# A change to a kernel

A Trainium2 kernel in Tile. Each change is traced through the code before it is run; then its result is given, and at the end why.

## The inputs

From the reference program:

~~~python
D_MODEL = 1024
BATCH = 1
SEQ = 512
DEPTH = 2
GRID_W = 64
D_FF = 2816
N_AB = (DEPTH + 1) // 2
N_C = DEPTH // 2
D_POOL = D_MODEL // 2
POOL_WINDOWS = (2, 4, 8, 16)
N_POOL_GROUPS = len(POOL_WINDOWS)
POOL_GROUP = D_POOL // N_POOL_GROUPS
D_SSM = D_MODEL - D_POOL
SSM_GROUP = 16
N_SSM_GROUPS = D_SSM // SSM_GROUP
SSM_STATE = 64
N_HEADS = 16
HEAD_DIM = D_MODEL // N_HEADS
D_ATTN = N_HEADS * HEAD_DIM
MAX_KH = 8
KW = 16
RMS_EPS = 1e-6
DT_MIN = 1e-3
DT_MAX = 1e-1
A_RE_MAX = -1e-4
kernel_name = 'hybrid_pool_s5_natten_macaron'
F32 = jnp.float32
_first_inputs = setup_inputs
_narrow_inputs = setup_inputs
~~~

The reference program's inputs, by name, type and shape:

~~~text
x: float32 [1, 512, 1024]
norm_g: float32 [2, 6, 1024]
ffn_w_gate: float32 [2, 2, 1024, 2816]
ffn_w_up: float32 [2, 2, 1024, 2816]
ffn_w_down: float32 [2, 2, 2816, 1024]
ab_w_in: float32 [1, 1024, 1024]
pool_w: float32 [1, 4, 128, 128]
pool_scale: float32 [1, 512]
ssm_A_re: float32 [1, 2, 32, 64]
ssm_A_im: float32 [1, 2, 32, 64]
ssm_log_dt: float32 [1, 2, 32]
ssm_B_re: float32 [1, 2, 32, 64, 16]
ssm_B_im: float32 [1, 2, 32, 64, 16]
ssm_C_re: float32 [1, 2, 32, 16, 64]
ssm_C_im: float32 [1, 2, 32, 16, 64]
ssm_D: float32 [1, 512]
ssm_w_glu: float32 [1, 512, 512]
ssm_b_glu: float32 [1, 512]
ab_w_out: float32 [1, 1024, 1024]
na_w_qkv: float32 [1, 1024, 3072]
na_rpb: float32 [1, 16, 15, 31]
na_w_out: float32 [1, 1024, 1024]
~~~

## The kernel

This version passes the check below. Parts that the changes do not touch are left out, as marked.

~~~python
from contextlib import ExitStack
from itertools import zip_longest
import concourse.bass as bass
import concourse.tile as tile
from concourse import mybir
from concourse._compat import with_exitstack
F32 = mybir.dt.float32
F32R = mybir.dt.float32r
BF16 = mybir.dt.bfloat16
I32 = mybir.dt.int32
AF = mybir.ActivationFunctionType
ALU = mybir.AluOpType
AX = mybir.AxisListType
PSUM = bass.MemoryType.PSUM
P = 128
D = 1024
KT = D // P
SEQ = 512
TT = SEQ // P
HALF = 512
NF = 22
NTAIL = 8
SSM_STEPS = (2, 2, 2, 2, 2, 2, 2, 2, 2, 2, 2, 2, 2, 2, 2, 2, 2)
N_PLAIN = (16, 2)
FAST_MUL = lambda nc: nc.gpsimd
FAST_S4 = lambda nc: nc.gpsimd
FIRST_LEAD = 7
SSM_UNITS = 6
SSM_FIRST = (0, 1, 2)
HEAD_SCALE = 0.125
ROUND = 12582912.0
TWO_PI = (6.28125, 0.0019350051879882812, 3.019915981956753e-07)
SIN_C = (1.0 / 6227020800, -1.0 / 39916800, 1.0 / 362880, -1.0 / 5040, 1.0 / 120, -1.0 / 6)
COS_C = (1.0 / 20922789888000, -1.0 / 87178291200, 1.0 / 479001600, -1.0 / 3628800, 1.0 / 40320, -1.0 / 720,
         1.0 / 24, -0.5)
EPS = 1e-6
RSQRT_MAGIC = 1597463007.0
RSQRT_C = (1.0, -0.49999804, 0.37499923, -0.31405616, 0.27450607)
class Weights:
    BUFS = {"w_raw": 2, "w_u": 2}
# ... lines 41 to 54 left out
    def _load(self, tag=None):
# ... lines 56 to 58 left out
        t = pool.tile([P, n], F32, tag=tag, bufs=self.BUFS[tag], name=tag)
# ... lines 60 to 69 left out
    def _free(self, z, kind):
        tag = z.pop(kind + "_live", None)
        if tag:
            self.live[tag] -= 1
    def _raw(self, kind, z):
        while kind not in z:
            self._load()
        return z[kind]
    def sums(self, z):
        if "s" in z:
            return
        g, u = self._raw("raw", z), self._raw("u", z)
        tt = self.nc.vector.tensor_tensor
        z["s"] = s = self.fast.tile([P, 1024], F32, tag="w_s", bufs=1, name="w_s")
        blocks = lambda x: x.rearrange("p (b n) -> p b n", n=HALF)
        tt(out=u[:, HALF:1024], in0=u[:, :HALF], in1=u[:, 1024:], op=ALU.add)
        tt(out=blocks(s), in0=g[:, :HALF].unsqueeze(1).broadcast_to([P, 2, HALF]), in1=blocks(u)[:, :2],
           op=ALU.subtract)
        FAST_S4(self.nc).tensor_tensor(out=u[:, :HALF], in0=g[:, HALF:], in1=s[:, HALF:], op=ALU.add)
    def source(self, kind, z):
        if kind in "pg":
            return self._raw("raw", z)
        return {"s": lambda: z["s"], "u": lambda: z["u"][:, HALF:], "h": lambda: z["u"][:, :HALF]}[kind]()
    def hi(self):
        kind, z = self.tiles[self.n_hi]
        src = self.source(kind, z)
        n = src.shape[-1]
        hi, lo = (self.pool.tile([P, 1024], F32R, tag=t, bufs=self.n_split, name=t) for t in ("w_hi", "w_lo"))
        step = n if kind == "p" else HALF
        for k in range(0, n, step):
            self.nc.scalar.copy(hi[:, k:k + step], src[:, k:k + step])
        self.hi_lo[self.n_hi] = (hi, lo)
        self.n_hi += 1
    def lo(self, engine=None):
        kind, z = self.tiles[self.split]
        src = self.source(kind, z)
# ... lines 106 to 108 left out
        hi, lo = self.hi_lo[self.split]
# ... lines 110 to 115 left out
    def fill(self, n, lo_engine=None):
        while self.split < min(self.used + n, len(self.tiles)):
            if self.fast is None and self.tiles[self.split][0] != "p":
                break
            if self.n_hi == self.split:
                self.hi()
            self.lo(lo_engine)
            self.load_ahead()
    def load_ahead(self):
        while self.loaded < len(self.loads):
            tag = "w_" + self.loads[self.loaded][0]
            if self.live[tag] == self.BUFS[tag] or tag == "w_u" and self.fast is None:
                break
            self._load()
    def take(self):
        i = self.taken
        if self.split <= i:
            self.fill(i + 1 - self.used)
        assert i < self.used + self.n_split
        self.taken += 1
        return self.hi_lo.pop(i)
    def done(self, n=1, fill=True):
        self.used += n
        if fill:
            self.fill(self.n_split - 1)
class Builder:
    def __init__(self, tc, ins, out):
        self.tc, self.nc, self.ins, self.out = tc, tc.nc, ins, out
    def mm3(self, ps, a, b, start, stop):
        mm = self.nc.tensor.matmul
        mm(ps, a[0], b[0], start=start, stop=False)
        mm(ps, a[0], b[1], start=False, stop=False)
        mm(ps, a[1], b[0], start=False, stop=stop)
    def bank(self, name):
        tag, bufs, n = self.psum_tags.get(name, ("ps", 8, 512))
        return self.psum.tile([P, n], F32, tag=tag, bufs=bufs, name=name)
    def new_psum(self, *halves, **tags):
        if self.psum is not None:
            self.psum.release()
        self.psum = self.tc.alloc_tile_pool(name="psum", space=PSUM, reuse_waits="tile")
        self.psum_tags = {n: (n, *b) if isinstance(b, tuple) else (n, b, 512) for n, b in tags.items()}
        for names in halves:
            self.psum_tags.update({n: (names[0], 4, 512) for n in names})
    def small(self, name, n=2):
        return self.base.tile([P, n], F32, tag="small_" + name, bufs=2, name=name)
    def rsqrt(self, v):
        *_, r = self.rsqrt_steps(v)
        return r
    def rsqrt_steps(self, v):
        V = self.nc.vector
# ... lines 166 to 182 left out
    def load_gpost(self, layer, k):
        self.gpost = self.base.tile([P, D], F32, tag="gpost", bufs=1, name="gpost")
        self.nc.sync.dma_start(self.gpost, self.ins["norm_g"][layer, k].partition_broadcast(P))
    def sumsq(self, out, src, scale, pool):
        junk = pool.tile([P, D], BF16, tag="junk", bufs=1, name="junk")
        self.nc.scalar.activation(out=junk[:, :src.shape[-1]], in_=src, func=AF.Square, scale=scale, accum_out=out)
    def chain_begin(self, pool, scale):
        self.c_pool, self.c_scale = pool, 1.0 / (32.0 * scale)
        self.c_eps = EPS / (scale * scale)
        self.fg = pool.tile([P, TT, D], F32, name="fg")
        self.c_ss = {}
    def post_pair(self, pair, half, ps):
        sl = slice(half * HALF, (half + 1) * HALF)
        ss = self.c_ss[pair, half] = self.small("ss%d" % half)
        for i in range(2):
            self.sumsq(ss[:, i:i + 1], ps[2 * pair + i], self.c_scale, self.c_pool)
            t = 2 * pair + 1 - i
            self.nc.vector.tensor_tensor(out=self.fg[:, t, sl], in0=ps[t], in1=self.gpost[:, sl], op=ALU.mult)
    def post_tile(self, t, half, ps, later=False):
        sl = slice(half * HALF, (half + 1) * HALF)
        if (t // 2, half) not in self.c_ss:
            self.c_ss[t // 2, half] = self.small("ss%d" % half)
        self.sumsq(self.c_ss[t // 2, half][:, t % 2:t % 2 + 1], ps[t], self.c_scale, self.c_pool)
        fg = lambda: self.nc.vector.tensor_tensor(out=self.fg[:, t, sl], in0=ps[t], in1=self.gpost[:, sl],
                                                  op=ALU.mult)
        if later:
            return fg
        fg()
    def residual(self, ts, parts=1):
        V = self.nc.vector
# ... lines 213 to 223 left out
    def h_sumsq(self, pool, pair):
        s = self.small("ss_h")
        for i in range(2):
            self.sumsq(s[:, i:i + 1], self.h[:, 2 * pair + i, :], 1.0 / 32.0, pool)
        return s
    def pre_norm(self, pool, pair, s, gain, order):
        nc, V = self.nc, self.nc.vector
        v = self.small("v")
        V.tensor_scalar(out=v, in0=s, scalar1=EPS, scalar2=None, op0=ALU.add)
        r = self.rsqrt(v)
        xn = [pool.tile([P, D], F32, tag="xn", bufs=4, name="xn") for _ in range(2)]
        for half in range(2):
            sl = slice(half * HALF, (half + 1) * HALF)
            h = [self.h[:, 2 * pair + i, sl] for i in range(2)]
            nc.scalar.activation(out=xn[0][:, sl], in_=h[0], func=AF.Copy, scale=r[:, 0:1])
            V.tensor_scalar(out=xn[1][:, sl], in0=h[1], scalar1=r[:, 1:2], scalar2=None, op0=ALU.mult)
        return lambda between=None: self.to_xT(xn, pair, gain, order, between)
    def to_xT(self, xn, pair, gain, order, between, by_tile=False):
        nc, V = self.nc, self.nc.vector
        ps = {}
        def transpose(kt, i):
            c = kt % 2 * 256 + i * P
            nc.tensor.transpose(ps[kt // 2][:, c:c + P], xn[i][:, kt * P:(kt + 1) * P], self.ident)
# ... lines 247 to 270 left out
    def part(self, x, order, pair):
        if pair is None:
            return x
        if order == "nat":
            return x[:, pair * 256:(pair + 1) * 256]
        if order == "mix":
            return x.rearrange("p (j c) -> p j c", j=8)[:, :, 32 * pair:32 * pair + 32]
        return x.rearrange("p (c r) -> p c r", r=8)[:, :, 4 * pair:4 * pair + 4]
    k_order = (0, 2, 1, 3, 4, 6, 5, 7)
    def proj_steps(self, ps, w, order, pair=None):
        wv = [x.rearrange("p (k n) -> p k n", k=KT) for x in w]
        out = self.part(ps, order, pair)
        for i, k in enumerate(self.k_order):
            self.mm3(out, (wv[0][:, k], wv[1][:, k]), [self.part(x[:, k, :], order, pair) for x in self.xT],
                     i == 0, i == KT - 1)
            if i % 2:
                yield
    def proj(self, *args):
        for _ in self.proj_steps(*args):
            pass
    def first_proj(self, n, order, before, start=None, each=None, after=None):
        pending, free = before
        ws = [self.W.take() for _ in range(n)]
        pss = [self.bank("ps_p") for _ in range(n)]
        for pair in range(2):
            for i, (ps, w) in enumerate(zip(pss, ws)):
                self.proj(ps, w, order, pair)
                if pair:
                    if each:
                        each(i, ps)
                    self.W.done(fill=after is None)
                    if after:
                        after(i)
            if pair == 0:
                pending()
                free()
                if start:
                    start()
        return pss
    def split_evac(self, hi, lo, src, scale=None, later=None):
        nc = self.nc
        if scale is None:
            nc.scalar.copy(hi, src)
            rest = lambda: nc.vector.tensor_tensor(out=lo, in0=src, in1=hi.bitcast(F32), op=ALU.subtract)
        else:
            nc.scalar.activation(out=hi, in_=src, func=AF.Copy, scale=scale)
            rest = lambda: nc.vector.scalar_tensor_tensor(out=lo, in0=src, scalar=scale, in1=hi.bitcast(F32),
                                                          op0=ALU.mult, op1=ALU.subtract)
        if later is None:
            rest()
        else:
            later.append(rest)
    def rows(self, ps, lhs, kt, t, w, j, start, stop):
        sl = slice(t * P, (t + 1) * P)
        self.mm3(ps, [x[:, sl] for x in lhs(kt)], [x[:, j * HALF:(j + 1) * HALF] for x in w], start, stop)
# ... lines 326 to 329 left out
        def product(i, t):
            w = tail[i // 2]
            self.rows(psB[t], lhs, kts[i], t, w, i % 2, not opened and i == 0, i == n - 1)
        def finish(ts, parts=1):
            for t, sl in self.residual(ts, parts):
                if nxt is None:
                    nc.sync.dma_start(self.out[t * P:(t + 1) * P, sl], self.h[:, t, sl])
            if nxt is not None:
                return self.h_sumsq(cp, ts[0] // 2)
# ... lines 339 to 363 left out
    def form_product(self, ps, w, x):
        for k in range(KT // 2):
            sl = slice(k * P, (k + 1) * P)
            self.mm3(ps, [z[:, sl] for z in w], [z[:, k] for z in x], k == 0, k == KT // 2 - 1)
    def x_block(self, k, n):
        return [x[:, 4 * k:4 * k + 4, 256 * n:256 * n + 256] for x in self.xT]
    def x_sums(self, forms, tmp):
        nc, tt, W = self.nc, self.nc.vector.tensor_tensor, self.W
# ... lines 372 to 374 left out
        def hi(n, x):
            nc.scalar.copy(forms[n][0], x)
        def lo(n, x):
            tt(out=forms[n][1], in0=x, in1=forms[n][0].bitcast(F32), op=ALU.subtract)
        W.load_ahead()
# ... lines 380 to 386 left out
        hi(1, t1)
        W.lo()
        tt(out=t3, in0=b22, in1=b12, op=ALU.subtract)
        lo(2, t2)
        t4 = b12
        pool(out=t4, in0=t2, in1=f32(1, 0)[0], op=ALU.add)
# ... lines 393 to 396 left out
        hi(3, t3)
        W.lo()
        lo(3, t3)
        yield
        W.hi()
        lo(1, t1)
        W.lo()
        yield
        W.hi()
        hi(4, t4)
        W.lo(nc.gpsimd)
        lo(4, t4)
        W.load_ahead()
        yield
    def g_pool(self):
        pool = self.tc.alloc_tile_pool(name="g", bufs=1)
        return pool, pool.tile([P, NF, SEQ], F32, name="g")
    def ffn(self, layer, which, nxt, before, ssm=None):
# ... lines 415 to 418 left out
        def start():
            z["up"] = tc.alloc_tile_pool(name="up", bufs=1)
            self.W.fast = tc.alloc_tile_pool(name="fast", bufs=1)
            z["t"] = t_pool = tc.alloc_tile_pool(name="xsum", bufs=1, side="right", reuse_waits="tile")
            z["forms"] = forms = {n: [t_pool.tile([P, 4, 256], F32R, name="xsum%d_%d" % (n, i)) for i in range(2)]
                                  for n in (2, 3, 1, 4)}
            tmp = [z["g"][1][:, NF - 6 + 2 * i:NF - 4 + 2 * i].rearrange("p a (b c) -> p (a b) c", c=256)
                   for i in range(3)]
            tmp += [z["up"].tile([P, 1024], F32, tag="m", bufs=2, name="m").rearrange("p (a c) -> p a c", c=256)
                    for _ in range(2)]
            z["sums"] = self.x_sums(forms, tmp)
            next(z["sums"], None)
        def finish(f, ps_g, ps_u):
            g = z["g"][1][:, f]
            nc.scalar.activation(out=g, in_=ps_g, func=AF.Silu)
            V.tensor_tensor(out=g, in0=g, in1=ps_u, op=ALU.mult)
        late = []
        if ssm:
            z["g"] = self.g_first
            pss = self.first_proj(4, "nat", before)
            for f in range(n_plain):
# ... lines 440 to 443 left out
                if f >= 2:
                    pss = []
                    for _ in range(2):
                        w = self.W.take()
                        pss.append(self.bank("ps_gu"))
                        self.proj(pss[-1], w, "nat")
                        self.W.done(fill=f < n_plain - 2)
                        if f >= n_plain - 2:
                            next(z["sums"], None)
                finish(f, *(pss[2 * f:2 * f + 2] if f < 2 else pss))
                for _ in range(SSM_STEPS[f] if f < n_plain - 2 else 0):
                    next(ssm, None)
        else:
            def begin():
                z["g"] = self.g_pool()
                start()
            pss = self.first_proj(4, "nat", before, begin, after=lambda i: next(z["sums"], None))
            late += [(f, *pss[2 * f:2 * f + 2]) for f in range(2)]
        (g_pool, graw), up_pool, t_pool, forms = (z[k] for k in ("g", "up", "t", "forms"))
        halves = lambda w: [[x[:, h * HALF:(h + 1) * HALF] for x in w] for h in range(2)]
        quarters = lambda x: x.rearrange("p (b n) -> p b n", n=256)
        rows = lambda f: graw[:, f:f + 2].rearrange("p f n -> p (f n)")
        def last_sums(f, up, m, m34):
            V.tensor_tensor(out=m[:, 256:768], in0=m[:, 256:768], in1=m34, op=ALU.add)
            if up:
                FAST_MUL(nc).tensor_tensor(out=rows(f), in0=rows(f), in1=m, op=ALU.mult)
            else:
                nc.scalar.activation(out=rows(f), in_=m, func=AF.Silu)
        for f in range(n_plain, NF, 2):
            for up in range(2):
                last = f + up == NF - 1
                m1, m26, m57, m34 = (self.bank("ps_gu") for _ in range(4))
                m = up_pool.tile([P, 1024], F32, tag="m", bufs=2, name="m")
                a11, a12 = halves(self.W.take())
                self.form_product(m1[:, :256], a11, self.x_block(0, 0))
                nc.scalar.copy(m[:, 256:512], m1[:, :256])
                self.form_product(m26[:, :256], a12, self.x_block(1, 0))
                self.W.done()
                while late:
                    finish(*late.pop(0))
                s3, s2 = halves(self.W.take())
                self.form_product(m26[:, 256:], s2, forms[2])
                V.tensor_tensor(out=quarters(m)[:, 0:4:3], in0=quarters(m)[:, 1:2].broadcast_to([P, 2, 256]),
                                in1=quarters(m26), op=ALU.add)
                self.form_product(m57[:, 256:], s3, forms[3])
                self.W.done()
                s1, a22 = halves(self.W.take())
                self.form_product(m57[:, :256], s1, forms[1])
# ... lines 492 to 494 left out
                self.form_product(m34[:, 256:], a22, forms[4])
                self.W.done(fill=not last)
                s4, _ = halves(self.W.take())
                self.form_product(m34[:, :256], s4, self.x_block(1, 1))
                self.W.done(fill=not last)
                if not last:
                    last_sums(f, up, m, m34)
        self.W.fast.release()
        self.W.fast = None
# ... lines 504 to 507 left out
        r_pools = {n: tc.alloc_tile_pool(name="gT%d" % n, bufs=1, side="right", reuse_waits="tile")
                   for n in ((8, 2) if ssm else (2, 8))}
        parts, ahead = {}, []
        def split_g(n):
            for _ in range(n):
                if not ahead:
                    return
                f = ahead.pop(0)
                bufs = 2 if (2 * NF - len(ahead) - 1) % 10 < 2 else 8
                g = r_pools[bufs].tile([P, 2, SEQ], F32R, tag="g", bufs=bufs, name="gT")
                hi, lo = parts[f] = [g[:, i] for i in range(2)]
                nc.scalar.copy(hi, graw[:, f])
                V.tensor_tensor(out=lo, in0=graw[:, f], in1=hi.bitcast(F32), op=ALU.subtract)
        order = self.b_order
        ahead += list(range(NF)) + order
        split_g(2)
        if ssm:
# ... lines 525 to 531 left out
        if ssm:
            free_pool = tc.alloc_tile_pool(name="free", bufs=1, side="right", reuse_waits="tile")
            free = [free_pool.tile([P, n], F32, name="free%d" % i) for i, n in enumerate((4608, 4608, 2048))]
            beside = self.ssm_tables(range(SSM_UNITS, self.N_UNIT), free)
        psA = [self.bank("ps_A") for _ in range(TT)]
        for i in range(NF // 2):
            w = self.W.take()
            for j in range(2):
                f = 2 * i + j
                if j:
                    next(beside, None)
                for t in range(TT):
                    self.rows(psA[t], parts.get, f, t, w, j, f == 0, f == NF - 1)
                split_g(1)
            self.W.done()
        for _ in beside:
            pass
# ... lines 549 to 553 left out
        for i in range(NF // 2):
            w = self.W.take()
            if i >= n_out // 2:
                tail.append(w)
                continue
            for j in range(2):
                next(beside, None)
                for t in range(TT):
                    self.rows(psB[t], parts.get, order[2 * i + j], t, w, j, i == 0 and j == 0, False)
                split_g(1)
            self.W.done()
        for _ in beside:
            pass
# ... lines 567 to 571 left out
        cp = tc.alloc_tile_pool(name="chain", bufs=1)
        self.chain_begin(cp, 0.5)
        for pair in range(2):
            self.post_pair(pair, 0, psA)
        pending = self.finish_rows(cp, psB, tail, order[n_out:], parts.get, True, nxt)
        return pending, lambda: [p.release() for p in (cp, *list(r_pools.values())[::-1])]
    KEY0 = (0, 64, 192, 320)
    NKEY = (192, 256, 256, 192)
    CHUNKS = (((0, 64, 0, 64), (64, 128, 1, 0)), ((0, 128, 1, 0), (128, 128, 2, 0)),
              ((0, 128, 2, 0), (128, 128, 3, 0)), ((0, 128, 3, 0), (128, 64, 0, 0)))
    def attention(self, nxt, before):
        tc, nc, V = self.tc, self.nc, self.nc.vector
        ins = self.ins
        self.load_gpost(1, 3)
        q, k, bias, later, z = {}, {}, {}, [], {}
        def run_later():
            while later:
                later.pop(0)()
        def load_bias(head):
            bias[head] = z["ap"].tile([P, 4, 256], F32, tag="bias", bufs=2, name="bias")
            nc.sync.dma_start(bias[head], ins["att_bias"][head])
        def evac_qk(d, hp, ps, scale, name, later=later):
            d[hp] = [z["ap"].tile([P, SEQ], F32R, tag=name + n, bufs=2, name=name + n) for n in ("_hi", "_lo")]
            self.split_evac(*d[hp], ps, scale, later)
        def start():
            for x in self.xT_all:
                V.tensor_copy(x[:, :, SEQ:], x[:, :, :64].bitcast(F32))
            z["op"] = tc.alloc_tile_pool(name="oT", bufs=1)
            z["oT"] = [z["op"].tile([P, KT, SEQ], F32R, name=n) for n in ("oT_hi", "oT_lo")]
            z["ap"] = tc.alloc_tile_pool(name="attn", bufs=1)
            load_bias(0)
            load_bias(1)
        def evac_first(i, ps):
            if i % 2:
                evac_qk(k, i // 2, ps, None, "k", None)
            else:
                evac_qk(q, i // 2, ps, HEAD_SCALE, "q", None)
        self.first_proj(4, "att", before, start, evac_first, lambda i: self.W.fill(0 if i == 2 else 4))
        op, ap, oT = (z[n] for n in ("op", "ap", "oT"))
        vt = [ap.tile([P, TT, D], F32R, name=n) for n in ("v_hi", "v_lo")]
        def keys(x, s):
            o = 448 if s == 0 else 128 * s - 64
            return x[:, o:o + 128]
        def v_steps(c):
            pv = [self.bank("ps_f") for _ in range(2)]
            for i in range(2):
                w = self.W.take()
                for j in range(4):
                    kt = 4 * i + j
                    for s in range(4):
                        o = s % 2 * 256
                        self.mm3(pv[s // 2][:, o:o + 256], [keys(x[:, kt, :], s) for x in self.xT_all],
                                 [x[:, j * 256:(j + 1) * 256] for x in w], kt == 0 and s % 2 == 0,
                                 kt == KT - 1 and s % 2 == 1)
                    if kt < KT - 1:
                        yield
                self.W.done()
            for b, ps in enumerate(pv):
                hi, lo = (x[:, 2 * b:2 * b + 2, c * 256:(c + 1) * 256] for x in vt)
                self.split_evac(hi, lo, ps.rearrange("p (s n) -> p s n", s=2), None, later)
            yield
        self.W.lo_engine = nc.gpsimd
        for _ in v_steps(0):
            pass
        self.new_psum(ps_f=3, ps_qk=1, ps_pt=2, ps_o=2)
        def qk_steps(hp):
            for d, scale, name in ((q, HEAD_SCALE, "q"), (k, None, "k")):
                w = self.W.take()
                ps = self.bank("ps_f")
                yield from self.proj_steps(ps, w, "att")
                self.W.done()
                evac_qk(d, hp, ps, scale, name)
        a_tail = []
        psA = {}
        def out_steps(tokens, kts):
            for kt in kts:
                if kt // 2 == len(a_tail):
                    a_tail.append(self.W.take())
                for t in tokens:
                    if t not in psA:
                        psA[t] = self.bank("ps_f" if t < 3 else "ps_o")
                    self.rows(psA[t], lambda i: [x[:, i, :] for x in oT], kt, t, a_tail[kt // 2], kt % 2,
                              kt == 0, kt == KT - 1)
                    yield
        def fillers():
            for c in self.FILL:
                yield from v_steps(c[1]) if c[0] == "v" else qk_steps(c[1])
            yield from out_steps((0, 1, 2), range(KT - 1))
        st = {}
        def scores(u):
            hp, a, t = u // 8, u // 4 % 2, u % 4
            rows, n = slice(64 * a, 64 * a + 64), self.NKEY[t]
            ps = self.bank("ps_qk")
            self.mm3(ps[:, :n], [x[rows, t * P:(t + 1) * P] for x in q[hp]],
                     [x[rows, self.KEY0[t]:self.KEY0[t] + n] for x in k[hp]], True, True)
            p = ap.tile([P, 256], F32, tag="p", bufs=5, name="p")
            m, s = self.small("att_m", 1), self.small("att_s", 1)
            V.tensor_tensor_reduce(out=p[:, :n], in0=ps[:, :n], in1=bias[2 * hp + a][:, t, :n], scale=-1.0,
                                   scalar=3e38, op0=ALU.add, op1=ALU.min, accum_out=m)
            nc.scalar.activation(out=p[:, :n], in_=p[:, :n], func=AF.Exp, scale=-1.0, bias=m, accum_out=s)
            st[u] = p, s
            if t == 3 and 2 * hp + a + 2 < 16:
                load_bias(2 * hp + a + 2)
        def normalize(u):
            p, s = st[u]
            r = self.small("att_r", 1)
            V.reciprocal(out=r, in_=s)
            n = self.NKEY[u % 4]
            V.tensor_scalar(out=p[:, :n], in0=p[:, :n], scalar1=r, scalar2=None, op0=ALU.mult)
        def transpose(u):
            p, _ = st[u]
            ps = self.bank("ps_pt")
            pt = [ap.tile([P, 2, P], F32R, tag="pt" + n, bufs=3, name="pt" + n) for n in ("_hi", "_lo")]
            ch = self.CHUNKS[u % 4]
            for c, (o, n, _, _) in enumerate(ch):
                nc.tensor.transpose(ps[:n, c * P:(c + 1) * P], p[:, o:o + n], self.ident)
            if ch[0][1] == ch[1][1]:
                self.split_evac(pt[0], pt[1], ps[:, :256].rearrange("p (c n) -> p c n", c=2), None, later)
            else:
                for c, (_, n, _, r) in enumerate(ch):
                    self.split_evac(pt[0][r:r + n, c], pt[1][r:r + n, c], ps[:n, c * P:(c + 1) * P],
                                    None, later)
            st[u] = pt
        def values(u):
            hp, a, t = u // 8, u // 4 % 2, u % 4
            if t == 0:
                st["o"] = self.bank("ps_o")
            o = st["o"]
            pt = st.pop(u)
            d0 = (2 * hp + a) * 64
            for c, (_, n, s, r) in enumerate(self.CHUNKS[t]):
                self.mm3(o[:64, t * P:(t + 1) * P], [x[r:r + n, s, d0:d0 + 64] for x in vt],
                         [x[r:r + n, c] for x in pt], c == 0, c == 1)
            if t == 3:
                hi, lo = (x[64 * a:64 * a + 64, hp, :].rearrange("p (r c) -> p r c", r=8) for x in oT)
                self.split_evac(hi, lo, o[:64].rearrange("p (c r) -> p r c", r=8), None, later)
        n_units, lag, fill, credit = 64, 3, fillers(), 0.0
        for slot in range(n_units + lag + 2):
            run_later()
            if 1 <= slot <= n_units:
                normalize(slot - 1)
            if slot >= lag + 2:
                values(slot - lag - 2)
            if lag <= slot < n_units + lag:
                transpose(slot - lag)
            if slot < n_units:
                scores(slot)
            credit += self.FILL_RATE
            while credit >= 1.0:
                next(fill, None)
                credit -= 1.0
        for _ in fill:
            pass
        run_later()
        self.W.lo_engine = V
        ap.release()
        cp = tc.alloc_tile_pool(name="chain", bufs=1)
        for _ in out_steps((0, 1, 2), (KT - 1,)):
            pass
        self.chain_begin(cp, 1.0)
        self.post_pair(0, 0, psA)
        for kt in range(KT):
            for _ in out_steps((3,), (kt,)):
                pass
            if kt % 2:
                self.W.done()
        self.post_pair(1, 0, psA)
        self.new_psum()
        psB = [self.bank("ps_B") for _ in range(TT)]
        tail = [self.W.take() for _ in range(4)]
        pending = self.finish_rows(cp, psB, tail, range(KT), lambda i: [x[:, i, :] for x in oT], False, nxt)
        return pending, lambda: (cp.release(), op.release())
    FILL_RATE = 1.35
    FILL = (("v", 1), ("q", 2), ("q", 3), ("v", 2), ("q", 4), ("q", 5), ("q", 6), ("v", 3), ("q", 7))
    N_UNIT = 8
    def ssm_dram(self):
        tile_ = lambda shape, name: self.dram.tile(shape, F32, name=name)
        self.m_dram = tile_([P, 8, 1024], "m_dram")
        self.g_dram = tile_([P, 8, 1024], "g_dram")
        self.i_dram = tile_([P, 32, P], "i_dram")
        self.k_dram = tile_([8, P, 240], "k_dram")
        self.kept_dram = [tile_([P, 1024], "kept_bb"), tile_([P, 576], "kept_lp")]
        self.e_dram = tile_([P, 4, 1024], "e_dram")
        self.z_dram = tile_([SEQ, SEQ], "z_dram")
        self.y_dram = tile_([SEQ, SEQ], "y_dram")
    def by_chunk(self, rows):
        return rows.rearrange("(g h) (j c) -> (h j) g c", h=16, j=8)
    def ssm_exp(self, x, scratch):
        V = self.nc.vector
# ... lines 761 to 774 left out
    def ssm_reduce(self, out, z, t):
        V = self.nc.vector
        V.tensor_scalar(out=t, in0=z, scalar1=0.15915494309189535, scalar2=ROUND, op0=ALU.mult, op1=ALU.add)
        V.tensor_scalar(out=t, in0=t, scalar1=-ROUND, scalar2=None, op0=ALU.add)
        for i, c in enumerate(TWO_PI):
            V.scalar_tensor_tensor(out=out, in0=t, scalar=-c, in1=out if i else z, op0=ALU.mult, op1=ALU.add)
    def cmul(self, out, x, y, tmp):
        tt = self.nc.vector.tensor_tensor
        tt(out=out[0], in0=x[0], in1=y[0], op=ALU.mult)
        tt(out=tmp[0], in0=x[1], in1=y[1], op=ALU.mult)
        tt(out=out[1], in0=x[0], in1=y[1], op=ALU.mult)
        tt(out=tmp[1], in0=x[1], in1=y[0], op=ALU.mult)
        tt(out=out[0], in0=out[0], in1=tmp[0], op=ALU.subtract)
        tt(out=out[1], in0=out[1], in1=tmp[1], op=ALU.add)
    def ssm_scalars(self):
        nc, V = self.nc, self.nc.vector
        self.ssm_small = self.g_first[0].tile([P, 17, 32], F32, name="ssm_small")
        pool = self.tc.alloc_tile_pool(name="ssm_scalars", bufs=1, side="right")
        free = pool.tile([P, 2016], F32, name="ssm_scratch")
# ... lines 794 to 800 left out
        yield
        s, q = yield from self.ssm_exp(par[:, 2], e1)
        stt(out=dt, in0=q, scalar=1.0, in1=s, op0=ALU.add, op1=ALU.mult)
        ts(out=are, in0=par[:, 0], scalar1=-1e-4, scalar2=None, op0=ALU.min)
# ... lines 805 to 811 left out
        yield
        s, q = yield from self.ssm_exp(x, e2)
        tt(out=em1, in0=q, in1=s, op=ALU.mult)
        stt(out=em1, in0=s, scalar=-1.0, in1=em1, op0=ALU.add, op1=ALU.add)
# ... lines 816 to 851 left out
    def carve(self, regions, **shapes):
        at, out = 0, []
        regions = [(r, r.shape[-1]) for r in regions]
        for name, shape in shapes.items():
            n = 1
            for s in shape:
                n *= s
            while at + n > regions[0][1]:
                regions.pop(0)
                at = 0
            dims = " ".join("abcde"[:len(shape)])
            v = regions[0][0][:, at:at + n].rearrange("p (%s) -> p %s" % (dims, dims),
                                                      **dict(zip("abcde", shape)))
            out.append(v)
            at += n
        return out
    def ssm_tables(self, units, regions):
# ... lines 869 to 906 left out
        for i in range(2):
            for a in range(2):
                nc.scalar.copy(bp[64 * i:64 * i + 64, :, 16 * a:16 * a + 16], bb[64 * a:64 * a + 64, i])
        def powers(i, d, u, ks):
            z = lp[:, i, :, 16 * d + 2 * u:16 * d + 2 * u + 2].rearrange("p k g -> p g k")[:, :, ks]
            return z.unsqueeze(3).broadcast_to(list(z.shape) + [16])
        def times_powers(out, x, u, d, ks):
            n = out[0].shape[2]
            col = slice(16 * d + 2 * u, 16 * d + 2 * u + 2)
            xk = [x[:, i, col].unsqueeze(2).broadcast_to([P, 2, n, 16]) for i in range(2)]
            self.cmul(out, xk, [powers(i, d, u, ks) for i in range(2)],
                      split(32 * n, "p (g k h) -> p g k h", g=2, h=16))
        def table_m(u):
            for d in range(2):
                out = [m[u % 2][:, i, d].rearrange("p g h k -> p g k h") for i in range(2)]
                for i in range(2):
                    nc.scalar.copy(out[i][:, :, 0 if d else 7], bb[:, i, 16 * d + 2 * u:16 * d + 2 * u + 2])
                at = slice(1, 8) if d else slice(0, 7)
                times_powers([z[:, :, at] for z in out], bb, u, d, slice(1, 8) if d else slice(7, 0, -1))
        def table_g(u):
            for d in range(2):
                for i in range(2):
                    nc.scalar.copy(gk[:, i, d, :, P:], cc[:, i, 16 * d + 2 * u:16 * d + 2 * u + 2])
                times_powers([gk[:, i, d, :, :P].rearrange("p g (h k) -> p g k h", k=8) for i in range(2)],
                             cc, u, d, slice(8, 0, -1) if d else slice(1, 9))
        def turn_m(u):
            for i in range(2):
                ps = self.bank("ps_m")
                for n in range(4):
                    nc.tensor.transpose(ps[:, n * P:(n + 1) * P],
                                        m[u % 2][:, i, n // 2, n % 2].rearrange("p h k -> p (h k)"), self.ident)
                nc.scalar.copy(mo[:, i], ps.rearrange("p (n q) -> p n q", n=4))
            nc.gpsimd.dma_start(self.m_dram[:, u], mo.rearrange("p i n q -> p (i n q)"))
        def pack(u):
            for i in range(2):
                for a in range(2):
                    for d in range(2):
                        nc.scalar.activation(out=gp[64 * i:64 * i + 64, d, :, a],
                                             in_=gk[64 * a:64 * a + 64, i, d],
                                             func=AF.Copy, scale=-1.0 if i else 1.0)
            g_out = self.g_dram[:, u].rearrange("p (d n k) -> p d n k", d=2, k=P)
            for d in range(2):
                nc.gpsimd.dma_start(g_out[:, d], gp[:, d, :, :, :P].rearrange("p g a k -> p (g a) k"))
        def lags(u):
            ps = []
            for d in range(2):
                ps.append(self.bank("ps_k"))
                for n in range(4):
                    nc.tensor.matmul(ps[d][32 * n:32 * n + 32, :144], bp[:, 16 * d + 2 * u + n // 2],
                                     gp[:, d, n // 2, n % 2], start=True, stop=True)
            for d in range(2):
                lag = kf[u % 2][:, P - P * d:240 - P * d].rearrange("p (k h) -> p h k", h=16)
                nc.scalar.copy(lag, ps[d][:, :P].rearrange("p (h k) -> p h k", k=8)[:, :, d:d + 7])
            nc.scalar.copy(kf[u % 2][:, 112:P], ps[1][:, P:144])
            later.append((u, ps[0]))
        def lag_zero(u, ps):
            k0 = kf[u % 2][:, 112:P]
            tt(out=k0, in0=ps[:, P:144], in1=k0, op=ALU.add)
            tt(out=k0, in0=k0, in1=dd[:, u], op=ALU.add)
            nc.gpsimd.dma_start(self.k_dram[u], kf[u % 2])
        later = []
# ... lines 968 to 983 left out
    def ssm_first(self):
        yield from self.ssm_scalars()
        pool = self.tc.alloc_tile_pool(name="ssm_tab", bufs=1)
        yield from self.ssm_tables(range(SSM_UNITS), [pool.tile([P, 11264], F32, name="ssm_tab")])
        pool.release()
# ... lines 989 to 1022 left out
    POOL_W = (2, 4, 8, 16)
    def mixer(self, nxt, before):
# ... lines 1025 to 1030 left out
        def load(*names):
            for kind, ct in names:
                ct = int(ct)
                src = {"m": self.m_dram[:, 2 * ct:2 * ct + 2], "g": self.g_dram[:, 2 * ct:2 * ct + 2],
                       "e": self.e_dram[:, ct], "i": self.i_dram[:, 8 * ct:8 * ct + 8]}[kind]
                shape = {"m": [P, 2, 2, 2, 2, P], "g": [P, 2, 2, 2, 2, P], "e": [P, 2, SEQ], "i": [P, 8, P]}[kind]
                tag = "c8" if kind in "mg" else "c4"
                t = con[ct, kind] = sp.tile(shape, F32, tag=tag, bufs=3, name="c" + kind)
                flat = " ".join("abcde"[:len(shape) - 1])
                nc.sync.dma_start(t.rearrange("p %s -> p (%s)" % (flat, flat)),
                                  src if kind == "e" else src.rearrange("p u x -> p (u x)"))
        def start():
            nonlocal yp, y, yhl, sp, us
            yp = tc.alloc_tile_pool(name="mix_y", bufs=1)
            y = yp.tile([P, 4, SEQ], F32, name="y")
            yhl = [yp.tile([P, 4, SEQ], F32R, name=n) for n in ("y_hi", "y_lo")]
            sp = tc.alloc_tile_pool(name="mix", bufs=1)
            us = sp.tile([P, 32, 64], F32, name="us")
            load("m0", "e0")
        def chunk_rows(ct, ps):
            zt = sp.tile([P, SEQ], F32, tag="yt", bufs=2, name="zt")
            nc.scalar.copy(zt, ps)
            rows = self.z_dram[ct * P:(ct + 1) * P]
            nc.scalar.dma_start(rows, zt)
            if ct == 2:
                u_rows(0)
        def u_rows(ct):
            nc.sync.dma_start(us[:, 8 * ct:8 * ct + 16], self.by_chunk(self.z_dram[ct * P:(ct + 2) * P]))
# ... lines 1059 to 1064 left out
        def inject(ct):
            m = con.pop((ct, "m"))
            x = con[ct, "x"] = self.bank("ps_x")
            for n in range(4):
                for d in range(2):
                    for i in range(2):
                        for a in range(2):
                            o = 512 * i + 256 * d + 64 * n
                            nc.tensor.matmul(x[64 * a:64 * a + 64, o:o + 64],
                                             m[:, n // 2, i, d, n % 2, 64 * a:64 * a + 64],
                                             us[:, 8 * ct + 2 * n + a, :], start=True, stop=True)
        def decay(ct):
            rho = con[ct, "rho"] = sp.tile([P, 2, 4, 64], F32, tag="rho", bufs=2, name="rho")
            for d in range(2):
                col = 16 * d + 4 * ct
                nc.scalar.copy(rho[:, d], self.rho8[:, col:col + 4].unsqueeze(2).broadcast_to([P, 4, 64]))
                nc.scalar.mul(rho[:, d, :, 63 * d:63 * d + 1], rho[:, d, :, 63 * d:63 * d + 1], 0.0)
        def scan(ct):
            e = con.pop((ct, "e"))
            x = con.pop((ct, "x")).rearrange("p (i t) -> p i t", i=2)
            t1, t2 = (sp.tile([P, 2, SEQ], F32, tag=n, bufs=1, name=n) for n in ("t1", "t2"))
            s = con[ct, "s"] = sp.tile([P, 8, 2, 64], F32, tag="s", bufs=2, name="s")
# ... lines 1087 to 1107 left out
        def permute(ct):
            inner = con.pop((ct, "i")).rearrange("p g (j h) -> p g j h", j=8)
            con[ct, "p"] = [sp.tile([P, 4, P], F32, tag="yt", bufs=2, name="perm") for _ in range(2)]
            for k, z in enumerate(con[ct, "p"]):
                nc.scalar.copy(z.rearrange("p g (h j) -> p g j h", j=8), inner[:, 4 * k:4 * k + 4])
        def output(ct):
# ... lines 1114 to 1128 left out
            yt = sp.tile([P, SEQ], F32, tag="yt", bufs=2, name="yt")
# ... lines 1130 to 1132 left out
        def y_rows(ct):
            nc.sync.dma_start(y[:, ct], self.y_dram[ct * P:(ct + 1) * P])
        def split_y(ct):
            hi, lo = (z[:, ct] for z in yhl)
            nc.scalar.copy(hi, y[:, ct])
            V.tensor_tensor(out=lo, in0=y[:, ct], in1=hi.bitcast(F32), op=ALU.subtract)
        def pool_tile(i):
# ... lines 1140 to 1143 left out
            z, s = (sp.tile([P, SEQ + 2 * pad], F32, tag="pz%d" % k, bufs=1, name="pz") for k in range(2))
            p = sp.tile([P, SEQ], F32, tag="pp", bufs=2, name="pp")
# ... lines 1146 to 1166 left out
            def rest():
                hl = [v[:, i] for v in yhl]
                nc.scalar.copy(hl[0], p)
                V.tensor_tensor(out=hl[1], in0=p, in1=hl[0].bitcast(F32), op=ALU.subtract)
            return rest
        def pool_out(i):
            ps = self.bank("ps_A" if i < 3 else "ps_p")
            self.mm3(ps, [z[:, i * P:(i + 1) * P] for z in w_pool], [v[:, i] for v in yhl], True, True)
            self.split_evac(xh[:, i], xl[:, i], ps, scol[:, i:i + 1])
        lhs = lambda kt: (xh[:, kt], xl[:, kt])
        psA, wA = [None] * TT, []
        def out_a(ts, kts):
            for kt, t in [(kt, t) for kt in kts for t in ts]:
                if kt // 2 == len(wA):
                    wA.append(self.W.take())
                if psA[t] is None:
                    psA[t] = self.bank("ps_A" if t < 3 else "ps_y")
                self.rows(psA[t], lhs, kt, t, wA[kt // 2], kt % 2, kt == 0, kt == KT - 1)
# ... lines 1185 to 1248 left out
        def glu(ds, kts):
            for kt, d in [(kt, d) for kt in kts for d in ds]:
                if d == len(psG):
                    psG.append(self.bank("ps_y"))
                self.mm3(psG[d], [z[:, kt % 2 * HALF + d * P:kt % 2 * HALF + (d + 1) * P] for z in wG[kt // 2]],
                         [z[:, kt] for z in yhl], kt == 0, kt == 3)
# ... lines 1255 to 1263 left out
        for d in range(4):
            s = sp.tile([P, SEQ], F32, tag="yt", bufs=2, name="sg")
# ... lines 1266 to 1275 left out
        cp = tc.alloc_tile_pool(name="chain", bufs=1)
# ... lines 1277 to 1301 left out
    def mid_weights(self, ly):
        w = self.ins
        if ly == 0:
            l = [w["w_in"][i] for i in (4, 5, 6, 7, 0, 1, 2, 3)] + [w["w_pool"]]
            l += [w["w_ao"][0, i] for i in range(2)] + [w["w_glu"][i] for i in range(2)]
            return l + [w["w_ao"][0, i] for i in (2, 3)] + [w["w_ao"][1, i] for i in range(4)]
        l = [w["w_qk"][hp, i] for hp in range(2) for i in range(2)]
        l += [w["w_v"][0, i] for i in range(2)]
        for kind, n in self.FILL:
            l += [w["w_v" if kind == "v" else "w_qk"][n, i] for i in range(2)]
        return l + [w["w_no"][half, i] for half in range(2) for i in range(4)]
    def build(self):
        tc, nc = self.tc, self.nc
        with ExitStack() as ctx:
            self.base = ctx.enter_context(tc.tile_pool(name="base", bufs=1))
            self.dram = ctx.enter_context(tc.tile_pool(name="dram", bufs=1, space=bass.MemoryType.DRAM))
            self.rho8 = self.base.tile([P, 32], F32, name="rho8")
            self.ssm_dram()
            self.psum = None
            self.new_psum()
            self.wpool = ctx.enter_context(tc.tile_pool(name="wpool", bufs=1))
            self.ident = self.base.tile([P, P], F32, name="ident")
            self.gcol = self.base.tile([P, 12 * KT], F32, name="gcol")
            self.mix_small = [self.base.tile([P, *n], F32, name="mix_" + k)
                              for k, *n in (("edge", 4, 16), ("scol", 4), ("bcol", 4))]
            self.h = self.base.tile([P, TT, D], F32, name="h")
            self.new_xT(0, side="right")
            self.W = Weights(nc, self.wpool, self.weight_list())
            with tc.manual_schedule():
                self.phases()
            self.xT_pool.release()
            self.psum.release()
    def new_xT(self, extra=64, **side):
        self.xT_pool = self.tc.alloc_tile_pool(name="xT", bufs=1, reuse_waits="tile", **side)
        self.xT_all = [self.xT_pool.tile([P, KT, SEQ + extra], F32R, name=n) for n in ("xT_hi", "xT_lo")]
        self.xT = [x[:, :, :SEQ] for x in self.xT_all]
    def first_norm(self, gain, order):
        nc = self.nc
        self.g_first = self.g_pool()
        cp = self.W.fast = self.tc.alloc_tile_pool(name="chain0", bufs=1)
# ... lines 1342 to 1369 left out
        for t in range(2):
            xn.append(cp.tile([P, D], F32, tag="xn", bufs=4, name="xn"))
# ... lines 1372 to 1389 left out
        self.W.fast = None
        return pending, cp.release, ssm
    def rsqrt_first(self, v):
        self.nc.vector.tensor_scalar(out=v, in0=v, scalar1=EPS, scalar2=None, op0=ALU.add)
        yield None
        yield from self.rsqrt_steps(v)
    def phases(self):
        *b, ssm = self.first_norm(0, "nat")
        b = self.ffn(0, 0, (2, "mix"), b, ssm)
        b = self.mixer((4, "nat"), b)
        b = self.ffn(0, 1, (6, "nat"), b)
        b = self.ffn(1, 0, (8, "att"), b)
        b = self.attention((10, "nat"), b)
        _, free = self.ffn(1, 1, None, b)
        free()
def lay_out(inputs):
# ... lines 1406 to 1418 left out
    bias = np.full((16, 4, 16, 8, 32, 8), -1e30, np.float32)
# ... lines 1420 to 1427 left out
    bias = bias.reshape(16, 4, P, 256).transpose(0, 2, 1, 3)
# ... lines 1429 to 1437 left out
    return {
# ... lines 1439 to 1442 left out
        "eye16": np.tile(np.eye(16, dtype=np.float32), (8, 1)),
# ... lines 1444 to 1462 left out
def kernel(**inputs):
# ... lines 1464 to 1468 left out
    for name, a in lay_out(inputs).items():
        arrays[f"in_{name}_dram"] = a = _np.ascontiguousarray(a)
        ins[name] = nc.dram_tensor(f"in_{name}_dram", a.shape, mybir.dt.from_np(a.dtype), kind="ExternalInput").ap()
    out = nc.dram_tensor("out_0_dram", (SEQ, D), F32, kind="ExternalOutput").ap()
# ... lines 1473 to 1477 left out
~~~

## The check

Each version is built for the chip and then run in the instruction-level simulator with its race detector on. The run must end, and the outputs must be finite and agree with the reference within bounds. A version can fail by a data race, a semaphore race, a deadlock, NaN or inf, wrong values, a read of memory that it has not written, or a refusal by the build. The simulator fills memory that was never written with NaN and refuses most reads of bytes that still belong to an earlier tile. Tile gives a tile its slot at its first write; tiles of one tag take their slots in the order in which the code first writes them, while other ready work may be reordered; a deadlock over slots is found when the kernel is built. The race detector takes semaphore waits and drains, with what follows from them, as order. Queue order serves between TensorE's matmuls and transposes, except in the row-tile case below; on another engine it does not order a compute instruction's write after an earlier compute instruction's read, whatever the distance. It also counts as data races, when nothing orders them, two engines on one PSUM bank and 32-partition quadrant, reads included; two matmuls from different row tiles of one tiling mode into one bank and quadrant; and two Pool instructions in which different Q7 cores both read or both write the same 16 partitions, the cores being counted from each operand's start partition. A wait on an engine's compute instruction covers its earlier compute instructions. Most reads of SBUF or PSUM bytes last written under another tensor's name are refused, padding included.

## Change 1, to the kernel above

~~~diff
--- before.py
+++ after.py
@@ -583,16 +583,34 @@
         tc, nc, V = self.tc, self.nc, self.nc.vector
         ins = self.ins
         self.load_gpost(1, 3)
-        q, k, bias, later, z = {}, {}, {}, [], {}
+        q, k, bias, later, spread, z = {}, {}, {}, [], [], {}
         def run_later():
             while later:
                 later.pop(0)()
+        def run_spread():
+            if spread and next(spread[0], 0) == 0:
+                spread.pop(0)
         def load_bias(head):
             bias[head] = z["ap"].tile([P, 4, 256], F32, tag="bias", bufs=2, name="bias")
             nc.sync.dma_start(bias[head], ins["att_bias"][head])
-        def evac_qk(d, hp, ps, scale, name, later=later):
-            d[hp] = [z["ap"].tile([P, SEQ], F32R, tag=name + n, bufs=2, name=name + n) for n in ("_hi", "_lo")]
-            self.split_evac(*d[hp], ps, scale, later)
+        own_other = lambda a: (slice(64 * a, 64 * a + 64), slice(64 - 64 * a, 128 - 64 * a))
+        def evac_q(hp, ps):
+            q[hp] = [z["ap"].tile([P, SEQ], F32R, tag="q%d" % a, bufs=2, name="q%d" % a) for a in range(2)]
+            for a, x in enumerate(q[hp]):
+                own, other = own_other(a)
+                lo = []
+                self.split_evac(x[own], x[other], ps[own], HEAD_SCALE, lo)
+                yield
+                lo[0]()
+        def evac_k(hp, ps):
+            k[hp] = [z["ap"].tile([P, SEQ], F32R, tag="k" + n, bufs=2, name="k" + n) for n in ("0", "1", "_lo")]
+            for a, x in enumerate(k[hp][:2]):
+                own, other = own_other(a)
+                lo = []
+                self.split_evac(x[own], k[hp][2][own], ps[own], None, lo)
+                yield
+                lo[0]()
+                nc.scalar.copy(x[other], x[own].bitcast(F32))
         def start():
             for x in self.xT_all:
                 V.tensor_copy(x[:, :, SEQ:], x[:, :, :64].bitcast(F32))
@@ -603,9 +621,9 @@
             load_bias(1)
         def evac_first(i, ps):
             if i % 2:
-                evac_qk(k, i // 2, ps, None, "k", None)
+                list(evac_k(i // 2, ps))
             else:
-                evac_qk(q, i // 2, ps, HEAD_SCALE, "q", None)
+                list(evac_q(i // 2, ps))
         self.first_proj(4, "att", before, start, evac_first, lambda i: self.W.fill(0 if i == 2 else 4))
         op, ap, oT = (z[n] for n in ("op", "ap", "oT"))
         vt = [ap.tile([P, TT, D], F32R, name=n) for n in ("v_hi", "v_lo")]
@@ -625,22 +643,25 @@
                                  kt == KT - 1 and s % 2 == 1)
                     if kt < KT - 1:
                         yield
-                self.W.done()
+                if i == 0:
+                    self.W.done()
             for b, ps in enumerate(pv):
                 hi, lo = (x[:, 2 * b:2 * b + 2, c * 256:(c + 1) * 256] for x in vt)
                 self.split_evac(hi, lo, ps.rearrange("p (s n) -> p s n", s=2), None, later)
+            self.W.done()
             yield
         self.W.lo_engine = nc.gpsimd
         for _ in v_steps(0):
             pass
         self.new_psum(ps_f=3, ps_qk=1, ps_pt=2, ps_o=2)
         def qk_steps(hp):
-            for d, scale, name in ((q, HEAD_SCALE, "q"), (k, None, "k")):
+            for evac in (evac_q, evac_k):
                 w = self.W.take()
                 ps = self.bank("ps_f")
                 yield from self.proj_steps(ps, w, "att")
+                spread.append(evac(hp, ps))
+                next(spread[-1])
                 self.W.done()
-                evac_qk(d, hp, ps, scale, name)
         a_tail = []
         psA = {}
         def out_steps(tokens, kts):
@@ -656,14 +677,20 @@
         def fillers():
             for c in self.FILL:
                 yield from v_steps(c[1]) if c[0] == "v" else qk_steps(c[1])
-            yield from out_steps((0, 1, 2), range(KT - 1))
+            yield from out_steps((0, 1), (0, 1))
+            yield from out_steps((2,), (0, 1))
+            yield from out_steps((0, 1, 2), range(2, KT - 1))
         st = {}
         def scores(u):
             hp, a, t = u // 8, u // 4 % 2, u % 4
             rows, n = slice(64 * a, 64 * a + 64), self.NKEY[t]
             ps = self.bank("ps_qk")
-            self.mm3(ps[:, :n], [x[rows, t * P:(t + 1) * P] for x in q[hp]],
-                     [x[rows, self.KEY0[t]:self.KEY0[t] + n] for x in k[hp]], True, True)
+            while u % 8 == 0 and spread:
+                run_spread()
+            tq = q[hp][a][:, t * P:(t + 1) * P]
+            hi, lo = (x[:, self.KEY0[t]:self.KEY0[t] + n] for x in (k[hp][a], k[hp][2]))
+            nc.tensor.matmul(ps[:, :n], tq, hi, start=True, stop=False)
+            nc.tensor.matmul(ps[:, :n], tq[rows], lo[rows], start=False, stop=True)
             p = ap.tile([P, 256], F32, tag="p", bufs=5, name="p")
             m, s = self.small("att_m", 1), self.small("att_s", 1)
             V.tensor_tensor_reduce(out=p[:, :n], in0=ps[:, :n], in1=bias[2 * hp + a][:, t, :n], scale=-1.0,
@@ -681,7 +708,7 @@
         def transpose(u):
             p, _ = st[u]
             ps = self.bank("ps_pt")
-            pt = [ap.tile([P, 2, P], F32R, tag="pt" + n, bufs=3, name="pt" + n) for n in ("_hi", "_lo")]
+            pt = [ap.tile([P, 2, P], F32R, tag="pt" + n, bufs=2, name="pt" + n) for n in ("_hi", "_lo")]
             ch = self.CHUNKS[u % 4]
             for c, (o, n, _, _) in enumerate(ch):
                 nc.tensor.transpose(ps[:n, c * P:(c + 1) * P], p[:, o:o + n], self.ident)
@@ -716,6 +743,7 @@
                 transpose(slot - lag)
             if slot < n_units:
                 scores(slot)
+            run_spread()
             credit += self.FILL_RATE
             while credit >= 1.0:
                 next(fill, None)
~~~

### Trace

1. The hunks, in order.
- Hunk 1: new list `spread` and `run_spread`; `evac_qk` is replaced by generators `evac_q` (tags `q0`, `q1`) and `evac_k` (tags `k0`, `k1`, `k_lo`), all [128, 512] F32R with bufs=2.
- Hunk 2: `evac_first` drains these generators with `list`.
- Hunk 3: the second `W.done()` of `v_steps` moves behind the evacuation. `qk_steps` appends an evacuation to `spread` and runs its first part.
- Hunk 4: `out_steps` order (0,1), then (2,), then all. `scores` flushes `spread` when `u % 8 == 0` and issues two matmuls instead of three.
- Hunk 5: `pt_hi`/`pt_lo` go from bufs=3 to 2.
- Hunk 6: one `run_spread()` per slot, ahead of the fillers.

2. Contents of the new operands. For a=0, `own` is 0:64 and `other` is 64:128; for a=1, 64:128 and slice(0, 64). `split_evac(x[own], x[other], ps[own], HEAD_SCALE, lo)` puts the scaled high part of the head in `own` and its low part in `other`. `evac_k` puts k high in `own`, k low in `k[hp][2][own]`, and copies high into `other`. The K=128 matmul sums qhi·khi + qlo·khi. The second, `tq[rows]` with `lo[rows]`, adds qhi·klo. These are the three products of the old `mm3`. All 128 partitions of `q0`, `q1`, `k0`, `k1` are written, and both halves of `k_lo`, so no NaN rows remain once a generator is exhausted.

3. Operand rules. DVE reads PSUM at `own` and one SBUF operand at `own`, and writes SBUF at `other`; that is one PSUM input and one SBUF input, so no second PSUM input and no pair of SBUF inputs in different quadrants. Starts are 0 or 64. The ACT copy into `other` reads SBUF as F32 and writes F32R, and repeats already rounded values. Pool touches no PSUM here.

4. Do the K=128 and K=64 matmuls into one bank race across row tiles? The detector counts different row tiles of one tiling mode. A full-height operand and a 64-row one are in different modes. `values` at t=0 accumulates K=64 at row 64 and K=128 in the same region, and t=3 does K=128 then K=64. Units of a=0 and a=1 share the single `ps_qk` bank, but the DVE read by `tensor_tensor_reduce` lies between them and releases the tile. The first matmul has start=True and covers the same `[:, :n]` as the second, so the accumulation bits are right.

5. Generator lengths. `next` number 1 gives high of a=0; number 2 gives low of a=0 and high of a=1; number 3 gives low of a=1 and ends, so `next(..., 0) == 0` pops. A yield gives None, and None == 0 is false. One evacuation needs its own first call plus two `run_spread` calls.

6. Can `scores` meet an unfinished q or k? Each FILL item has 8 yields, and the k evacuation starts at the next call. After slot s, floor(1.35(s+1)) steps are done. q2/k2 start their last evacuation at step 17 (slot 12), needed at slot 16. k4: step 41, slot 30, needed at slot 32; slot 31 runs part 2, and the `while` in `scores(32)` runs the rest. k7: step 73, slot 54, flushed by slot 56. So each is complete before its first reader. Nothing is left in `spread` at the end.

7. Does a first write of a q or k tile need a slot whose last reader comes later in the code? `q0` for hp=3 is written at step 21, slot 15; it reuses hp=1, whose last unit `scores(15)` stands before the fillers in that slot. hp=6: step 53, slot 39, reusing hp=4, last unit `scores(39)`, again earlier. hp=2: slot 9 after `scores(7)`. hp=7: slot 51 after 47. `q1` comes one part later, `k0` four steps after `q0`, and `k1`, `k_lo` later still. The flush at `scores(8*hp)` can start hp+1's second tile, but it reuses hp-1, whose scores have all been issued. No cycle.

8. `ps_f` has 3 banks, and a bank is now held until part 3. Banks rotate: v1 takes A, B; q2 C; k2 A; q3 B; k3 C; v2 takes A and B in one step. v2 starts at step 25 (slot 18); q3's evacuation began at step 21 (slot 15) and ends by slot 17. k2 ended by slot 14. For v3: q6 began at slot 39, v3 starts at step 57, slot 42. Four steps span at least two slot boundaries even in a 2,1,2 pattern, which gives the two `run_spread` calls, and those precede the fillers.

9. The tail of the fillers. At step 73 k7's first part is issued and psA[0] takes a bank already read by v3's evacuation. psA[1] at step 74, slot 54, takes q7's bank, finished by slot 53. psA[2] now comes at step 77, slot 57, and takes k7's bank, flushed at slot 56. With the old order psA[2] would be at step 75, so the reordering matters. `a_tail` still grows at kt 0, 2, 4, 6, because `kt // 2 == len(a_tail)` is false for the (2,) pass. From step 79 the order is the old one, so the oT reads keep their places.

10. `pt` with two slots. In slot s, `values(s-5)` reads before `transpose(s-3)` writes `pt_hi`, so the reused slot (unit s-5) has its reader issued. `pt_lo` of unit s-3 is first written by `run_later` in slot s+1, and its predecessor's reader was issued in slot s. `values(s-3)` follows in slot s+2, with both parts written. No deadlock.

11. `v_steps`: two takes and two `done` calls remain; the second is still before the final yield, so the next `take` sees the same `used`. The low evacuation of `v_steps(0)` still sits in `later` across `new_psum`, as an unchanged line; `run_later` in slot 0 issues it before any write into the new banks. `evac_first` leaves nothing in `spread`.

12. Cross-engine order: the ACT write of `x[own]`, the DVE read of it, the ACT copy and the matmuls are on named tiles, so waits are generated. ACT and DVE reads of one `ps` are in one tensor and are serialised by bank.

13. Space: q and k go from 16 KiB to 20 KiB per partition, pt from 6 KiB to 4 KiB, net +2 KiB. `n_split` is set in left-out lines, so the total cannot be formed.

14. Weighing: no race, stale read or slot cycle appears. The riskiest new access is the third use of a `ps_f` bank while an evacuation is spread over slots; it is closed by `run_spread()` ahead of the fillers and by the (0, 1) / (2,) split of `out_steps`. The residual risk is the 2 KiB growth. The forecast is a pass.

Verdict before the run: it passes the check (chance of passing: 85 in 100).

### Result

The version passed the check.

## Why change 1 passed

A near version was refused by the build:

~~~text
ValueError: Not enough space for pool "attn" with 71 kb per partition, max_allocated=0 in MemoryType.SB. There was 69.78125 kb per partition left
  Pool allocated at kernel.py:609
  line 1486, in kernel: Builder(tc, ins, out).build()
  line 1327, in build: with ExitStack() as ctx:
~~~

From that version to this one (the hunks that bear on the fault; 6 others are left out):

~~~diff
--- before.py
+++ after.py
@@ -694,5 +709,5 @@
             p, _ = st[u]
             ps = self.bank("ps_pt")
-            pt = [ap.tile([P, 2, P], F32R, tag="pt" + n, bufs=3, name="pt" + n) for n in ("_hi", "_lo")]
+            pt = [ap.tile([P, 2, P], F32R, tag="pt" + n, bufs=2, name="pt" + n) for n in ("_hi", "_lo")]
             ch = self.CHUNKS[u % 4]
             for c, (o, n, _, _) in enumerate(ch):
~~~

The tightest place is the space of pool `attn`. Its tiles, in KiB per partition:

- `bias`: 2 x 4 = 8
- `q0` and `q1`: 8
- `k0`, `k1` and `k_lo`: 12
- `v_hi` and `v_lo`: 32
- `p`: 5
- `pt_hi` and `pt_lo` with `bufs=3`: 6

The sum is 71, the near version's message exactly, against 69.78125 left. This version's `tag="pt" + n, bufs=2` takes one 1 KiB slot from each of two tags. The sum becomes 69 and fits by 0.78125 KiB. The deciding rule comes from the message and the code: a pool's tiles, each tag times its `bufs`, must fit in what is left.

Two slots must also suffice for the schedule. In slot s, `values(slot - lag - 2)` reads unit s-5 before `transpose(slot - lag)` first writes `pt_hi` of unit s-3, which takes the same slot. `pt_lo` of unit s-3 is written by `run_later()` in slot s+1, later still. The last reader is therefore issued before each reuse. The pass agrees with this in the simulator; a chip run is not run.

The trace in hindsight. The forecast was right. Step 10 decided the two-slot reuse; step 13 had the correct net growth, 67 to 69 KiB, but stopped at "the total cannot be formed". The pool's own 69 KiB could be summed from the printed tiles; only the 69.78125 KiB left could not, so that step rested on left-out lines. The pass settles its doubt. Step 3 is false in one part: "writes SBUF at `other`" holds for `evac_q`, while `evac_k` writes its low part to `k[hp][2][own]`. The slot and step counts in steps 6 to 9 recount correctly.

To carry over. When a change adds tile tags to a pool that is nearly full, sum every tag times its `bufs` in that pool. Where `bufs` is cut to make room, check that the last reader of each reused slot is issued before the next first write.
